# Depthwise convolution: tap split redrawn across the engines, Vector accumulation moved to PSUM, diagonals built early in their own pool

A Trainium2 kernel in Tile, reviewed for correctness before it was run.

## The reference

~~~python
import jax, jax.numpy as jnp
from jax import lax
import numpy as np
D_MODEL = 1024
BATCH = 1
SEQ = 256
DEPTH = 2
CHUNK = 64
N_MIXERS = 2
N_CONV_LAYERS = (DEPTH + 1) // 2
N_MLA_LAYERS = DEPTH // 2
D_FF = 2816
FFN_RES_WEIGHT = 0.5
CONV_WIDTH = 31
N_HEADS = 8
QK_NOPE = 128
QK_ROPE = 64
V_HEAD = 128
Q_LORA = 512
KV_LORA = 256
ROPE_THETA = 10000.0
Q_BLOCK = 128
RMS_EPS = 1e-6
POS_OFFSET_MAX = 65536
kernel_name = "hybrid_conformer_conv_mla_macaron"
def rmsnorm(x, g):
    xf = x.astype(jnp.float32)
    y = xf * lax.rsqrt(jnp.mean(xf * xf, axis=-1, keepdims=True) + RMS_EPS) * g.astype(jnp.float32)
    return y.astype(x.dtype)
def swiglu_ffn(h, w1, w3, w2):
    return (jax.nn.silu(h @ w1) * (h @ w3)) @ w2
def conv_module(h, w_pw1, w_dw, g_norm, w_pw2):
    u = h @ w_pw1
    a, b = jnp.split(u, 2, axis=-1)
    u = a * jax.nn.sigmoid(b)
    u = lax.conv_general_dilated(
        u, w_dw[:, None, :].astype(u.dtype), window_strides=(1,),
        padding=[(CONV_WIDTH - 1, 0)],
        dimension_numbers=("NWC", "WIO", "NWC"),
        feature_group_count=D_MODEL)
    u = jax.nn.silu(rmsnorm(u, g_norm))
    return u @ w_pw2
def apply_rope(x, cos, sin):
    half = x.shape[-1] // 2
    xf = x.astype(jnp.float32)
    x1, x2 = xf[..., :half], xf[..., half:]
    out = jnp.concatenate([x1 * cos - x2 * sin, x2 * cos + x1 * sin], axis=-1)
    return out.astype(x.dtype)
def mla(h, positions, w_a, g_q, g_kv, w_uq, w_ukv, w_o):
    a = h @ w_a
    c_q = rmsnorm(a[..., :Q_LORA], g_q)
    c_kv = rmsnorm(a[..., Q_LORA:Q_LORA + KV_LORA], g_kv)
    k_rope = a[..., Q_LORA + KV_LORA:]
    q = jnp.einsum("bsc,chd->bshd", c_q, w_uq)
    q_nope, q_rope = q[..., :QK_NOPE], q[..., QK_NOPE:]
    kv = jnp.einsum("bsc,chd->bshd", c_kv, w_ukv)
    k_nope, v = kv[..., :QK_NOPE], kv[..., QK_NOPE:]
    inv_freq = ROPE_THETA ** (-2.0 * jnp.arange(QK_ROPE // 2, dtype=jnp.float32) / QK_ROPE)
    ang = positions.astype(jnp.float32)[..., None] * inv_freq
    cos, sin = jnp.cos(ang), jnp.sin(ang)
    q_rope = apply_rope(q_rope, cos[:, :, None, :], sin[:, :, None, :])
    k_rope = apply_rope(k_rope, cos, sin)
    seq = h.shape[1]
    scale = (QK_NOPE + QK_ROPE) ** -0.5
    chunk_id = jnp.arange(seq) // CHUNK
    outs = []
    for blk in range(seq // Q_BLOCK):
        q0, q1 = blk * Q_BLOCK, (blk + 1) * Q_BLOCK
        s = (jnp.einsum("bqhd,bkhd->bhqk", q_nope[:, q0:q1], k_nope[:, :q1],
                        preferred_element_type=jnp.float32)
             + jnp.einsum("bqhr,bkr->bhqk", q_rope[:, q0:q1], k_rope[:, :q1],
                          preferred_element_type=jnp.float32)) * scale
        mask = chunk_id[q0:q1, None] >= chunk_id[None, :q1]
        s = jnp.where(mask[None, None], s, -jnp.inf)
        p = jax.nn.softmax(s, axis=-1).astype(v.dtype)
        outs.append(jnp.einsum("bhqk,bkhd->bqhd", p, v[:, :q1]))
    o = jnp.concatenate(outs, axis=1)
    return o.reshape(o.shape[0], seq, N_HEADS * V_HEAD) @ w_o
def setup_inputs(seed: int = 0) -> dict:
    key = jax.random.key(seed)
    ks = jax.random.split(key, 24)
    f32 = jnp.float32
    def w(k, shape, fan_in):
        return jax.random.normal(k, shape, f32) * (fan_in ** -0.5)
    def gain(k, shape):
        return 1.0 + 0.02 * jax.random.normal(k, shape, f32)
    x = jax.random.normal(ks[0], (BATCH, SEQ, D_MODEL), f32)
    offset = jax.random.randint(ks[1], (BATCH, 1), 0, POS_OFFSET_MAX, dtype=jnp.int32)
    positions = offset + jnp.arange(SEQ, dtype=jnp.int32)[None, :]
    return {
        "x": x,
        "positions": positions,
        "ffn_norm1": gain(ks[2], (DEPTH, D_MODEL)),
        "ffn1_w1": w(ks[3], (DEPTH, D_MODEL, D_FF), D_MODEL),
        "ffn1_w3": w(ks[4], (DEPTH, D_MODEL, D_FF), D_MODEL),
        "ffn1_w2": w(ks[5], (DEPTH, D_FF, D_MODEL), D_FF),
        "mix_norm": gain(ks[6], (DEPTH, D_MODEL)),
        "ffn_norm2": gain(ks[7], (DEPTH, D_MODEL)),
        "ffn2_w1": w(ks[8], (DEPTH, D_MODEL, D_FF), D_MODEL),
        "ffn2_w3": w(ks[9], (DEPTH, D_MODEL, D_FF), D_MODEL),
        "ffn2_w2": w(ks[10], (DEPTH, D_FF, D_MODEL), D_FF),
        "conv_w_pw1": w(ks[11], (N_CONV_LAYERS, D_MODEL, 2 * D_MODEL), D_MODEL),
        "conv_w_dw": w(ks[12], (N_CONV_LAYERS, CONV_WIDTH, D_MODEL), CONV_WIDTH),
        "conv_norm": gain(ks[13], (N_CONV_LAYERS, D_MODEL)),
        "conv_w_pw2": w(ks[14], (N_CONV_LAYERS, D_MODEL, D_MODEL), D_MODEL),
        "mla_w_a": w(ks[15], (N_MLA_LAYERS, D_MODEL, Q_LORA + KV_LORA + QK_ROPE), D_MODEL),
        "mla_q_norm": gain(ks[16], (N_MLA_LAYERS, Q_LORA)),
        "mla_kv_norm": gain(ks[17], (N_MLA_LAYERS, KV_LORA)),
        "mla_w_uq": w(ks[18], (N_MLA_LAYERS, Q_LORA, N_HEADS, QK_NOPE + QK_ROPE), Q_LORA),
        "mla_w_ukv": w(ks[19], (N_MLA_LAYERS, KV_LORA, N_HEADS, QK_NOPE + V_HEAD), KV_LORA),
        "mla_w_o": w(ks[20], (N_MLA_LAYERS, N_HEADS * V_HEAD, D_MODEL), N_HEADS * V_HEAD),
        "final_norm": gain(ks[21], (D_MODEL,)),
    }
def reference(x, positions, ffn_norm1, ffn1_w1, ffn1_w3, ffn1_w2, mix_norm, ffn_norm2,
              ffn2_w1, ffn2_w3, ffn2_w2, conv_w_pw1, conv_w_dw, conv_norm, conv_w_pw2,
              mla_w_a, mla_q_norm, mla_kv_norm, mla_w_uq, mla_w_ukv, mla_w_o, final_norm):
    h = x
    for i in range(DEPTH):
        h = h + FFN_RES_WEIGHT * swiglu_ffn(rmsnorm(h, ffn_norm1[i]), ffn1_w1[i], ffn1_w3[i], ffn1_w2[i])
        m = rmsnorm(h, mix_norm[i])
        j = i // N_MIXERS
        if i % N_MIXERS == 0:
            h = h + conv_module(m, conv_w_pw1[j], conv_w_dw[j], conv_norm[j], conv_w_pw2[j])
        else:
            h = h + mla(m, positions, mla_w_a[j], mla_q_norm[j], mla_kv_norm[j],
                        mla_w_uq[j], mla_w_ukv[j], mla_w_o[j])
        h = h + FFN_RES_WEIGHT * swiglu_ffn(rmsnorm(h, ffn_norm2[i]), ffn2_w1[i], ffn2_w3[i], ffn2_w2[i])
    return rmsnorm(h, final_norm)
_drawn_inputs = setup_inputs
def setup_inputs(seed=0):
    import zlib
    import numpy as np
    out = dict(_drawn_inputs(seed))
    spreads = {}
    factors = {'ffn_norm1': 4.755,
     'mix_norm': 4.206,
     'ffn_norm2': 5.764,
     'conv_norm': 3.963,
     'mla_q_norm': 8.0,
     'mla_kv_norm': 8.0,
     'final_norm': 2.762}
    for name, (base, spread) in spreads.items():
        noise = np.random.default_rng([zlib.crc32(name.encode()), seed]).standard_normal(out[name].shape)
        drawn = base * np.exp(spread * noise) if base else spread * noise
        out[name] = __import__('jax').numpy.asarray(drawn.astype(out[name].dtype))
    for name, factor in factors.items():
        out[name] = (out[name] * factor).astype(out[name].dtype)
    return out
~~~

## The kernel before

This version passed the check below.

~~~python
import math
from contextlib import ExitStack
import numpy as np
import concourse.bass as bass
import concourse.tile as tile
from concourse import mybir
from concourse.masks import make_identity
from concourse._compat import with_exitstack
F32 = mybir.dt.float32
F32R = mybir.dt.float32r
BF16 = mybir.dt.bfloat16
I32 = mybir.dt.int32
AF = mybir.ActivationFunctionType
ALU = mybir.AluOpType
AX = mybir.AxisListType
P = 128
D = 1024
S = 256
NT = S // P
KT = D // P
DFF = 2816
NF = DFF // P
HB = 2048
CHUNK = 64
TAPS = 31
PAD = TAPS - 1
H = 8
NOPE = 128
ROPE = 64
VH = 128
QL = 512
KVL = 256
THETA = 10000.0
EPS = 1e-6
RAW_BUFS = 3
W_BUFS = 4
WARM = 20
WARM_MS = 8
WARM_Z = 10
PIECES = 2
BEHIND = 6
CONV_CHUNKS = ((0, 1), (2, 3), (4, 5), (6, 7))
CONV_POOL = (((0, 17, 31),), ((2, 0, 31), (3, 0, 31)))
CONV_DVE = (((0, 0, 17), (1, 0, 31)), ((4, 0, 31), (7, 7, 31)))
CONV_PE = ((5, 0, 31), (7, 0, 7), (6, 0, 31))
CONV_ORDER = (1, 0, 5, 4, 7, 6, 2, 3)
SCALE = float((NOPE + ROPE) ** -0.5)
GCOL = {}
_n = 0
for _name, _w in (("ffn1_0", 8), ("ffn1_1", 8), ("mix_0", 8), ("mix_1", 8), ("ffn2_0", 8),
                  ("ffn2_1", 8), ("conv", 8), ("q", 4), ("kv", 2)):
    GCOL[_name] = _n
    _n += _w
NG = _n
def _parts(x, n, bits):
    out = []
    for _ in range(n):
        e = math.frexp(x)[1] - bits
        p = math.floor(x * 2.0 ** -e) * 2.0 ** e
        out.append(p)
        x -= p
    return out + [x]
@with_exitstack
def trunk(ctx: ExitStack, tc: tile.TileContext, x, pos, invf, gains, gfin, wdw,
          f1w13, f1w2, f2w13, f2w2, cw1, cw2, wa, wuq, wukv, wo, out):
    nc = tc.nc
    const = ctx.enter_context(tc.tile_pool(name="const", bufs=1))
    rawp = ctx.enter_context(tc.tile_pool(name="raw", bufs=RAW_BUFS))
    wp = ctx.enter_context(tc.tile_pool(name="w", bufs=W_BUFS))
    xp = ctx.enter_context(tc.tile_pool(name="x", bufs=1))
    tmp = ctx.enter_context(tc.tile_pool(name="tmp", bufs=2))
    small = ctx.enter_context(tc.tile_pool(name="small", bufs=4))
    ps = ctx.enter_context(tc.tile_pool(name="ps", bufs=1, space=bass.MemoryType.PSUM))
    n_uid = [0]
    def uid(s):
        n_uid[0] += 1
        return f"{s}_{n_uid[0]}"
    BANKS = {"A": 4, "B": 3, "C": 1}
    def bank(tag, name):
        return ps.tile([P, 512], F32, tag=tag, name=uid(name), bufs=BANKS[tag])
    blocks = []
    for i in range(2):
        for w13, w2 in ((f1w13, f1w2), (f2w13, f2w2)):
            for cc_ in range(6):
                for m in range(2):
                    blocks += [w13[i, m, 2 * cc_ + a_] for a_ in range(2 if cc_ < 5 else 1)]
            blocks += [w2[i, a_] for a_ in range(NF // 2)]
            if w13 is f1w13:
                if i == 0:
                    blocks += [cw1[a_] for a_ in range(8)] + [cw2[a_] for a_ in range(KT // 2)]
                else:
                    blocks += [wa[0], wa[1], wa[2][:, :1280], wa[3][:, :1280]]
                    blocks += [wuq[2], wuq[0], wukv[0], wukv[1], wuq[1]]
                    blocks += [wo[a_] for a_ in range(H // 2)]
    loaded = []
    n_used = [0]
    ahead_of = {}
    def order(ins, first):
        tc.add_manual_dep(ins.ins, first.name, mybir.DependencyInfo(
            mybir.DependencyClass.NoSync, mybir.DependencyReason.DATA), reason="order")
    def behind(ins):
        for first in ahead_of.get(ins.ins.engine, [])[-BEHIND:]:
            order(ins, first)
    def load(src, pieces=1, dmas=1):
        n = src.shape[-1]
        raw = rawp.tile([P, HB], F32, tag="raw", name=uid("raw"))
        hi = wp.tile([P, HB], F32R, tag="hi", name=uid("hi"))
        lo = wp.tile([P, HB], F32R, tag="lo", name=uid("lo"))
        if dmas == 1:
            nc.sync.dma_start(raw[:, :n], src)
        for i in range(pieces):
            c = slice(i * n // pieces, (i + 1) * n // pieces)
            if dmas > 1:
                nc.sync.dma_start(raw[:, c], src[:, c])
            behind(nc.scalar.copy(hi[:, c], raw[:, c]))
            behind(nc.vector.tensor_sub(lo[:, c], raw[:, c], hi[:, c].bitcast(F32)))
        return hi, lo
    def urgent(f):
        def g(*args, **kw):
            traced = nc.cur_bb.bb.instructions
            n = len(traced)
            with tc.high_priority():
                r = f(*args, **kw)
            last = {ins.engine: ins for ins in traced[n:]}
            for engine, ins in last.items():
                ahead_of.setdefault(engine, []).append(ins)
            return r
        return g
    def load_ahead(ahead=W_BUFS - 2):
        while len(loaded) < min(len(blocks), n_used[0] + ahead):
            loaded.append(load(blocks[len(loaded)], *((4, 4) if len(loaded) < 2 else (PIECES, 1))))
    def weights(n=1, more=True):
        out = []
        for _ in range(n):
            n_used[0] += 1
            if more:
                load_ahead()
            else:
                load_ahead(0)
            out.append(loaded[n_used[0] - 1])
        return out
    G = const.tile([P, NG], F32, name="G")
    nc.sync.dma_start(G, gains)
    h = [const.tile([P, D], F32, name=f"h{tb}") for tb in range(NT)]
    ident = const.tile([P, P], F32, name="ident")
    make_identity(nc, ident)
    neghalf = const.tile([P, 1], F32, name="neghalf")
    nc.gpsimd.memset(neghalf, -0.5)
    nc.scalar.activation(const.tile([P, 1], F32, name="silu"), neghalf, AF.Silu)
    still = const.tile([P, 256], BF16, name="still")
    nc.vector.memset(still, 0.0)
    def keep_warm(n, tag="C", after=None):
        b = bank(tag, "warm")
        for _ in range(n):
            mm = nc.tensor.matmul(b[:, :256], still[:, :P], still, start=True, stop=True)
            if after is not None:
                order(mm, after.ins)
    keep_warm(WARM)
    def mm3(o, ah, al, bh, bl, start, stop):
        nc.tensor.matmul(o, ah, bl, start=start, stop=False)
        nc.tensor.matmul(o, ah, bh, start=False, stop=False)
        nc.tensor.matmul(o, al, bh, start=False, stop=stop)
    def tbs(tb):
        return slice(tb * P, (tb + 1) * P)
    def rstd(src, n, name, scale_in=1.0):
        nh = n // 2
        ss = small.tile([P, 2], F32, tag="ss", name=uid("ss"))
        for i in range(2):
            junk = tmp.tile([P, 512], F32, tag="s", name=uid("junk"))
            nc.scalar.activation(junk[:, :nh], src[:, i * nh:(i + 1) * nh], AF.Square, scale=scale_in,
                                 accum_out=ss[:, i:i + 1])
        ms = small.tile([P, 2], F32, tag="ms", name=uid("ms"))
        nc.gpsimd.tensor_tensor(ms[:, 0:1], ss[:, 0:1], ss[:, 1:2], op=ALU.add)
        nc.gpsimd.tensor_scalar(ms[:, 1:2], ms[:, 0:1], 1.0 / n, EPS, op0=ALU.mult, op1=ALU.add)
        r = small.tile([P, 1], F32, tag="r", name=uid(name))
        nc.gpsimd.tensor_tensor(r, ms[:, 1:2], neghalf, op=ALU.pow)
        return r
    def transposed(src, q, n):
        b = bank("B", "tp")
        for j in range(n):
            nc.tensor.transpose(b[:, j * P:(j + 1) * P], src[:, (q + j) * P:(q + j + 1) * P], ident)
        return b
    @urgent
    def split_rows(src, q, n, gcol, dh, dl, tb):
        b = transposed(src, q, n)
        for j in range(n):
            k = q + j
            g = G[:, gcol + k:gcol + k + 1]
            nc.scalar.activation(dh[:, k, tbs(tb)], b[:, j * P:(j + 1) * P], AF.Copy, scale=g)
        for j in range(n):
            k = q + j
            g = G[:, gcol + k:gcol + k + 1]
            nc.vector.scalar_tensor_tensor(dl[:, k, tbs(tb)], b[:, j * P:(j + 1) * P], g,
                                           dh[:, k, tbs(tb)].bitcast(F32), op0=ALU.mult, op1=ALU.subtract)
    class Norm:
        def __init__(self, gname, half=False):
            self.col = GCOL[gname]
            self.half = half
            self.whole = False
            self.xh = xp.tile([P, KT, S], F32R, tag="Xh", name=uid("Xh"))
            self.xl = xp.tile([P, KT, S], F32R, tag="Xl", name=uid("Xl"))
            self.r = [None] * NT
            self.rh = [None] * NT
        def part(self, tb, q):
            split_rows(h[tb], 4 * q, 4, self.col, self.xh, self.xl, tb)
        @urgent
        def rms(self, tb):
            self.r[tb] = rstd(h[tb], D, "R")
            if self.half:
                r = small.tile([P, 1], F32, tag="rh", name=uid("rh"))
                nc.gpsimd.tensor_scalar(r, self.r[tb], 0.5, None, op0=ALU.mult)
                self.rh[tb] = r
        def early(self, i):
            if i == 1:
                self.part(0, 0)
            elif i == 2:
                self.part(0, 1)
                self.rms(0)
            elif i == 3:
                self.part(1, 0)
        def late(self):
            if not self.whole:
                self.part(1, 1)
                self.rms(1)
    class Final:
        def __init__(self, act):
            self.act = act
            self.gf = act.tile([P, D], F32, tag="gf", name="gf")
            nc.sync.dma_start(self.gf, gfin.partition_broadcast(P))
        def rows(self, tb):
            r = rstd(h[tb], D, "R")
            y = []
            for d in range(2):
                c = slice(d * 512, d * 512 + 512)
                t = self.act.tile([P, 512], F32, tag="hg", name=uid("hg"), bufs=4)
                nc.vector.tensor_mul(t, h[tb][:, c], self.gf[:, c])
                y.append(t)
            for d in range(2):
                c = slice(d * 512, d * 512 + 512)
                if d == 0:
                    nc.vector.tensor_scalar(y[d], y[d], r, None, op0=ALU.mult)
                else:
                    nc.scalar.activation(y[d], y[d], AF.Copy, scale=r)
                (nc.sync, nc.scalar)[d].dma_start(out[tbs(tb), c], y[d])
        def early(self, i):
            if i >= 2:
                self.rows(i - 2)
    class Rows:
        def __init__(self, zh, zl, nk):
            self.zh, self.zl, self.nk = zh, zl, nk
            self.o = {(tb, d): bank("A", "o") for tb in range(NT) for d in range(2)}
        def mm(self, part, i, tb, d):
            hi, lo = part
            for j in range(2):
                f = 2 * i + j
                c = slice(j * D + d * 512, j * D + d * 512 + 512)
                mm3(self.o[tb, d], self.zh[:, f, tbs(tb)], self.zl[:, f, tbs(tb)], hi[:, c], lo[:, c],
                    f == 0, f == self.nk - 1)
        def block(self, i):
            part, = weights()
            for tb in range(NT):
                for d in range(2):
                    self.mm(part, i, tb, d)
        def finish(self, rh, make_next, act):
            nb = self.nk // 2
            parts = weights(2)
            @urgent
            def add(tb, d):
                c = slice(d * 512, d * 512 + 512)
                if rh is None:
                    nc.vector.tensor_add(h[tb][:, c], self.o[tb, d], h[tb][:, c])
                else:
                    nc.vector.scalar_tensor_tensor(h[tb][:, c], self.o[tb, d], rh[tb], h[tb][:, c],
                                                   op0=ALU.mult, op1=ALU.add)
            nxt = None
            for i, (tb, d) in enumerate((tb, d) for tb in range(NT) for d in range(2)):
                for a, part in enumerate(parts):
                    self.mm(part, nb - 2 + a, tb, d)
                c = slice(d * 512, d * 512 + 512)
                add(tb, d)
                if nxt is None:
                    nxt = make_next(act)
                nxt.early(i)
            return nxt
    def ffn(X, make_next):
        with tc.tile_pool(name=uid("ffn"), bufs=1) as act:
            return ffn_in(act, X, make_next)
    def ffn_in(act, X, make_next):
        Gh = act.tile([P, NF, S], F32R, tag="Gh", name=uid("Gh"))
        Gl = act.tile([P, NF, S], F32R, tag="Gl", name=uid("Gl"))
        pend = []
        def flush():
            for c, tb, w, g in pend:
                b = transposed(g, 0, w // P)
                f = slice(4 * c, 4 * c + w // P)
                bv = b[:, :w].rearrange("p (j t) -> p j t", t=P)
                nc.scalar.copy(Gh[:, f, tbs(tb)], bv)
                nc.vector.tensor_sub(Gl[:, f, tbs(tb)], bv, Gh[:, f, tbs(tb)].bitcast(F32))
            pend.clear()
        for c in range(6):
            w = 512 if c < 5 else 256
            kn = HB // w
            u = {}
            for m in range(2):
                parts = weights(KT // kn, X.whole or c > 0 or m > 0)
                for tb in range(NT):
                    u[m, tb] = bank("A", "u")
                order = [(k, tb) for k in range(KT) for tb in range(NT)]
                if not (X.whole and c == 0 and m == 0):
                    order.sort(key=lambda t: (t[0] // kn, t[1]))
                if not X.whole and c == 0 and m == 0:
                    order.sort(key=lambda t: t[1])
                for i, (k, tb) in enumerate(order):
                    hi, lo = parts[k // kn]
                    j = k % kn
                    mm3(u[m, tb][:, :w], X.xh[:, k, tbs(tb)], X.xl[:, k, tbs(tb)], hi[:, j * w:(j + 1) * w],
                        lo[:, j * w:(j + 1) * w], k == 0, k == KT - 1)
                    if c == 0 and m == 0 and i == KT - 1:
                        X.late()
                        load_ahead()
                    if m == 0 and i == kn - 1:
                        flush()
            for tb in range(NT):
                s = tmp.tile([P, 512], F32, tag="s", name=uid("s"))
                nc.scalar.activation(s[:, :w], u[0, tb][:, :w], AF.Silu, scale=X.r[tb])
                g = tmp.tile([P, 512], F32, tag="g", name=uid("g"))
                nc.vector.tensor_mul(g[:, :w], s[:, :w], u[1, tb][:, :w])
                pend.append((c, tb, w, g))
        o = Rows(Gh, Gl, NF)
        for i in range(NF // 2 - 2):
            o.block(i)
            if i == 0:
                flush()
        return o.finish(X.rh, make_next, act)
    def conv(X, make_next):
        with tc.tile_pool(name="conv", bufs=1) as act:
            return conv_in(act, X, make_next)
    def conv_in(act, X, make_next):
        dw = const.tile([P, KT, TAPS], F32, name="dw")
        nc.sync.dma_start(dw, wdw)
        ones = const.tile([P, P], F32, name="ones")
        nc.gpsimd.memset(ones, 1.0)
        V = act.tile([P, KT, PAD + S], F32, tag="V", name="V")
        nc.gpsimd.memset(V[:, :, :PAD], 0.0)
        Y = act.tile([P, KT, S], F32, tag="Y", name="Y")
        diag = {}
        nd = 0
        for k, j0, j1 in CONV_PE:
            n = j1 - j0
            diag[k] = act.tile([P, 32 if n == TAPS else n, P], F32, tag=f"diag{nd}", name=uid("diag"))
            nd += 1
        def diagonals(i):
            k, j0, j1 = CONV_PE[i]
            for j in range(j0, j1, 4):
                n = min(4, j1 - j)
                behind(nc.gpsimd.tensor_tensor(diag[k][:, j - j0:j - j0 + n, :],
                                               ident.unsqueeze(1).to_broadcast([P, n, P]),
                                               dw[:, k, j:j + n].unsqueeze(2).to_broadcast([P, n, P]), op=ALU.mult))
        pend = []
        def flush():
            for ks, tb, v in pend:
                n = len(ks)
                b = transposed(v, 0, n)
                nc.scalar.copy(V[:, ks[0]:ks[0] + n, PAD + tb * P:PAD + (tb + 1) * P],
                               b[:, :n * P].rearrange("p (j t) -> p j t", t=P))
            pend.clear()
        @urgent
        def glu(u, n, tb):
            sg = tmp.tile([P, 512], F32, tag="s", name=uid("sg"))
            nc.scalar.activation(sg[:, :n], u[:, n:2 * n], AF.Sigmoid, scale=X.r[tb])
            v = tmp.tile([P, 512], F32, tag="g", name=uid("v"))
            nc.vector.scalar_tensor_tensor(v[:, :n], u[:, :n], X.r[tb], sg[:, :n], op0=ALU.mult, op1=ALU.mult)
            return v
        for i, ks in enumerate(CONV_CHUNKS):
            n = len(ks) * P
            w = 2 * n
            kn = HB // w
            parts = weights(len(ks), i > 0)
            u = [bank("A", "u") for _ in range(NT)]
            for tb in range(NT):
                for k in range(KT):
                    hi, lo = parts[k // kn]
                    j = k % kn
                    mm3(u[tb][:, :w], X.xh[:, k, tbs(tb)], X.xl[:, k, tbs(tb)], hi[:, j * w:(j + 1) * w],
                        lo[:, j * w:(j + 1) * w], k == 0, k == KT - 1)
                if tb == 0:
                    flush()
                    if i == 0:
                        X.late()
                        load_ahead()
                        for d in range(len(CONV_PE)):
                            diagonals(d)
                pend.append((ks, tb, glu(u[tb], n, tb)))
        flush()
        part = {}
        def in_turns(group):
            return sorted((((j - j0) / (j1 - j0), k, j, j == j0) for k, j0, j1 in group for j in range(j0, j1)))
        def taps_dve(group):
            for _, k, j, first in in_turns(group):
                v, w = V[:, k, j:j + S], dw[:, k, j:j + 1]
                if first:
                    nc.vector.tensor_scalar(Y[:, k, :], v, w, None, op0=ALU.mult)
                else:
                    nc.vector.scalar_tensor_tensor(Y[:, k, :], v, w, Y[:, k, :], op0=ALU.mult, op1=ALU.add)
        def taps_pool(group):
            y = {}
            for k, j0, j1 in group:
                y[k] = Y[:, k, :]
                if j1 - j0 < TAPS:
                    y[k] = act.tile([P, S], F32, tag=f"part{k}", name=uid("part"))
                    part[k] = y[k]
            for _, k, j, first in in_turns(group):
                v, w = V[:, k, j:j + S], dw[:, k, j:j + 1]
                if first:
                    nc.scalar.activation(y[k], v, AF.Copy, scale=w)
                else:
                    p = act.tile([P, S], F32, tag="prod", name=uid("prod"), bufs=6)
                    nc.scalar.activation(p, v, AF.Copy, scale=w)
                    nc.gpsimd.tensor_tensor(y[k], y[k], p, op=ALU.add)
        def taps_pe(k, j0, j1):
            b = bank("A", "y")
            for j in range(j0, j1):
                nc.tensor.matmul(b[:, :S], diag[k][:, j - j0, :], V[:, k, j:j + S], start=(j == j0),
                                 stop=(j == j1 - 1))
            if j1 - j0 < TAPS:
                part[k] = b[:, :S]
            else:
                nc.scalar.copy(Y[:, k, :], b[:, :S])
        load_ahead(W_BUFS)
        for item in CONV_PE[:-1]:
            taps_pe(*item)
        for group in CONV_POOL:
            taps_pool(group)
        for group in CONV_DVE:
            taps_dve(group)
        for k, p in part.items():
            nc.vector.tensor_add(Y[:, k, :], Y[:, k, :], p)
        msb = [bank(t, "ms") for t in "CB"]
        for i, k in enumerate(CONV_ORDER):
            if k == CONV_PE[-1][0]:
                taps_pe(*CONV_PE[-1])
            sq = act.tile([P, S], F32, tag="sq", name=uid("sq"), bufs=2)
            nc.scalar.activation(sq, Y[:, k, :], AF.Square)
            for tb in range(NT):
                last = nc.tensor.matmul(msb[tb][:, :1], sq[:, tbs(tb)], ones[:, :1], start=(i == 0),
                                        stop=(i == KT - 1))
        nc.scalar.activation(small.tile([P, 1], F32, tag="silu", name="silu2"), sq[:, :1], AF.Silu)
        keep_warm(WARM_MS, "A", last)
        ms = small.tile([P, NT], F32, tag="msc", name="msc")
        for tb in range(NT):
            nc.vector.tensor_scalar(ms[:, tb:tb + 1], msb[tb][:, :1], 1.0 / D, EPS, op0=ALU.mult, op1=ALU.add)
        rc = small.tile([P, NT], F32, tag="rc", name="rc")
        nc.gpsimd.tensor_tensor(rc, ms, neghalf.to_broadcast([P, NT]), op=ALU.pow)
        rb = bank("C", "rb")
        for tb in range(NT):
            dg = act.tile([P, P], F32, tag="dg", name=uid("dg"), bufs=2)
            nc.vector.tensor_scalar(dg, ident, rc[:, tb:tb + 1], None, op0=ALU.mult)
            last = nc.tensor.matmul(rb[:, tbs(tb)], ones, dg, start=True, stop=True)
        keep_warm(WARM_Z, "A", last)
        Z = act.tile([P, 2 * KT, S], F32R, tag="diag0", name="Z")
        Zh, Zl = Z[:, :KT, :], Z[:, KT:, :]
        for k in range(KT):
            z = act.tile([P, S], F32, tag="prod", name=uid("z"), bufs=6)
            nc.vector.tensor_mul(z, Y[:, k, :], rb[:, :S])
            g = G[:, GCOL["conv"] + k:GCOL["conv"] + k + 1]
            nc.scalar.activation(Zh[:, k, :], z, AF.Silu, scale=g)
            z2 = act.tile([P, S], F32, tag="prod", name=uid("z2"), bufs=6)
            nc.scalar.activation(z2, z, AF.Silu, scale=g)
            nc.vector.tensor_sub(Zl[:, k, :], z2, Zh[:, k, :].bitcast(F32))
        o = Rows(Zh, Zl, KT)
        for i in range(KT // 2 - 2):
            o.block(i)
        return o.finish(None, make_next, act)
    def rope_tables():
        pi = const.tile([P, NT], I32, name="pi")
        nc.sync.dma_start(pi, pos)
        fr = const.tile([P, 32], F32, name="fr")
        nc.sync.dma_start(fr, invf)
        pf = const.tile([P, NT], F32, name="pf")
        nc.vector.tensor_copy(pf, pi)
        ang = const.tile([P, NT, 32], F32, name="ang")
        for tb in range(NT):
            nc.vector.tensor_scalar(ang[:, tb, :], fr, pf[:, tb:tb + 1], None, op0=ALU.mult)
        a = ang.rearrange("p t f -> p (t f)")
        shape = [P, NT * 32]
        magic = 1.5 * 2.0 ** 23
        k = const.tile(shape, F32, name="turns")
        nc.vector.tensor_scalar(k, a, 1.0 / (2 * math.pi), magic, op0=ALU.mult, op1=ALU.add)
        nc.vector.tensor_scalar(k, k, -magic, None, op0=ALU.add)
        kh = const.tile(shape, F32, name="turns_h")
        nc.vector.tensor_scalar(kh, k, 1.0 / 2048, magic, op0=ALU.mult, op1=ALU.add)
        nc.vector.tensor_scalar(kh, kh, -magic, 2048.0, op0=ALU.add, op1=ALU.mult)
        kl = const.tile(shape, F32, name="turns_l")
        nc.vector.tensor_sub(kl, k, kh)
        r = const.tile(shape, F32, name="red")
        nc.vector.tensor_copy(r, a)
        for p in _parts(2 * math.pi, 3, 12):
            for kk in (kh, kl):
                nc.vector.scalar_tensor_tensor(r, kk, -p, r, op0=ALU.mult, op1=ALU.add)
        lim = 3.1415925
        nc.vector.tensor_scalar(r, r, -lim, lim, op0=ALU.max, op1=ALU.min)
        ra = const.tile(shape, F32, name="red_abs")
        nc.vector.tensor_scalar(ra, r, -1.0, None, op0=ALU.mult)
        nc.vector.tensor_max(ra, ra, r)
        nc.vector.tensor_scalar(ra, ra, -1.0, math.pi / 2, op0=ALU.mult, op1=ALU.add)
        cc = const.tile([P, NT, 2, 32], F32, name="cc")
        sn = const.tile([P, NT, 2, 32], F32, name="sn")
        r3 = r.rearrange("p (t f) -> p t f", f=32)
        ra3 = ra.rearrange("p (t f) -> p t f", f=32)
        for i in range(2):
            nc.scalar.activation(cc[:, :, i, :], ra3, AF.Sin)
        nc.scalar.activation(sn[:, :, 0, :], r3, AF.Sin, scale=-1.0)
        nc.scalar.activation(sn[:, :, 1, :], r3, AF.Sin)
        return cc, sn
    def rope(dst, src, n, cc, sn, tb):
        w = n * 64
        t1 = tmp.tile([P, 512], F32, tag="s", name=uid("rp1"))
        t2 = tmp.tile([P, 512], F32, tag="g", name=uid("rp2"))
        a = t1[:, :w].rearrange("p (n i f) -> p n i f", i=2, f=32)
        b = t2[:, :w].rearrange("p (n i f) -> p n i f", i=2, f=32)
        full = [P, n, 2, 32]
        nc.vector.tensor_tensor(a, src, cc[:, tb, :, :].unsqueeze(1).to_broadcast(full), op=ALU.mult)
        for i in range(2):
            nc.vector.tensor_tensor(b[:, :, i, :], src[:, :, 1 - i, :],
                                    sn[:, tb, i, :].unsqueeze(1).to_broadcast([P, n, 32]), op=ALU.mult)
        nc.vector.tensor_add(dst, t1[:, :w], t2[:, :w])
    def mla(X, make_next, cc, sn):
        with tc.tile_pool(name="mla", bufs=1) as act:
            return mla_in(act, X, make_next, cc, sn)
    def mla_in(act, X, make_next, cc, sn):
        R = X.r
        CQ = act.tile([P, H, S], F32R, tag="CQ", name="CQ")
        CQh, CQl = CQ[:, :4, :], CQ[:, 4:, :]
        CKh = act.tile([P, 2, S], F32R, tag="CKh", name="CKh")
        CKl = act.tile([P, 2, S], F32R, tag="CKl", name="CKl")
        KR = act.tile([P, S], F32, tag="KR", name="KR")
        mq = const.tile([P, P], BF16, name="mq")
        nc.gpsimd.memset(mq, 0.0)
        nc.gpsimd.memset(mq[0:1, :CHUNK], 1.0)
        mk = const.tile([P, CHUNK], BF16, name="mk")
        nc.gpsimd.memset(mk, 0.0)
        nc.gpsimd.memset(mk[0:1, :], -1e30)
        def low(parts, w, tb):
            u = bank("A", "a")
            for a in range(2):
                hi, lo = parts[a]
                for j in range(4):
                    k = 4 * a + j
                    mm3(u[:, :w], X.xh[:, k, tbs(tb)], X.xl[:, k, tbs(tb)], hi[:, j * w:(j + 1) * w],
                        lo[:, j * w:(j + 1) * w], k == 0, k == KT - 1)
            return u
        @urgent
        def normed(u, n, tb):
            r2 = rstd(u[:, :n], n, "r2", scale_in=R[tb])
            rr = small.tile([P, 1], F32, tag="rr", name=uid("rr"))
            nc.gpsimd.tensor_tensor(rr, r2, R[tb], op=ALU.mult)
            cn = act.tile([P, n], F32, tag=f"cn{n}", name=uid("cn"), bufs=2)
            nc.vector.tensor_scalar(cn, u[:, :n], rr, None, op0=ALU.mult)
            return cn
        def key_rope(u, tb):
            kx = act.tile([P, 64], F32, tag="kx", name=uid("kx"), bufs=2)
            nc.vector.tensor_scalar(kx, u[:, KVL:KVL + ROPE], R[tb], None, op0=ALU.mult)
            kd = act.tile([P, 2, 64], F32, tag="kd", name=uid("kd"), bufs=2)
            for i in range(2):
                rope(kd[:, i, :], kx.rearrange("p (n i f) -> p n i f", n=1, i=2), 1, cc, sn, tb)
            return kd.rearrange("p i f -> p (i f)")
        parts = weights(2, False)
        cq, ck, kd = [], [], []
        for tb in range(NT):
            u = low(parts, QL, tb)
            if tb == 0:
                X.late()
                load_ahead()
            cq.append(normed(u, QL, tb))
        parts = weights(2)
        for tb in range(NT):
            u = low(parts, KVL + ROPE, tb)
            ck.append(normed(u, KVL, tb))
            kd.append(key_rope(u, tb))
            split_rows(cq[tb], 0, 4, GCOL["q"], CQh, CQl, tb)
        QR = act.tile([P, 4, S], F32, tag="QR", name="QR")
        KN = xp.tile([P, H, S], F32, tag="Xh", name="KN")
        QN = xp.tile([P, H, S], F32, tag="Xl", name="QN")
        VV = act.tile([P, NT, H * VH], F32, tag="VV", name="VV")
        def nope(part, dst, nk, ch, cl, width, h0, heads):
            hi, lo = part
            for i in range(heads[0], heads[1], 2):
                b = bank("A", "nope")
                for e in range(2):
                    for k in range(nk):
                        c = slice(k * width + (i + e) * P, k * width + (i + e + 1) * P)
                        mm3(b[:, e * S:(e + 1) * S], hi[:, c], lo[:, c], ch[:, k, :], cl[:, k, :],
                            k == 0, k == nk - 1)
                nc.scalar.copy(dst[:, h0 + i:h0 + i + 2, :], b.rearrange("p (e t) -> p e t", t=S))
        (hi, lo), = weights()
        qr = []
        for tb in range(NT):
            u = bank("A", "qr")
            for k in range(4):
                mm3(u, CQh[:, k, tbs(tb)], CQl[:, k, tbs(tb)], hi[:, k * 512:(k + 1) * 512],
                    lo[:, k * 512:(k + 1) * 512], k == 0, k == 3)
            if tb == 0:
                for t in range(NT):
                    split_rows(ck[t], 0, 2, GCOL["kv"], CKh, CKl, t)
            q = act.tile([P, 512], F32, tag="cn512", name=uid("qrope"), bufs=2)
            rope(q, u.rearrange("p (n i f) -> p n i f", i=2, f=32), H, cc, sn, tb)
            qr.append(q)
        part, = weights()
        nope(part, QN, 4, CQh, CQl, 512, 0, (0, 4))
        for t in range(NT):
            b = transposed(kd[t], 0, 1)
            nc.scalar.copy(KR[:, tbs(t)], b[:, :P])
        for tb in range(NT):
            b = transposed(qr[tb], 0, 4)
            nc.scalar.copy(QR[:, :, tbs(tb)], b.rearrange("p (j t) -> p j t", t=P))
        kpart, = weights()
        nope(kpart, KN, 2, CKh, CKl, D, 0, (0, H))
        (hi, lo), = weights()
        for tb in range(NT):
            for d in range(2):
                b = bank("A", "v")
                for k in range(2):
                    c = slice(k * D + d * 512, k * D + d * 512 + 512)
                    mm3(b, CKh[:, k, tbs(tb)], CKl[:, k, tbs(tb)], hi[:, c], lo[:, c], k == 0, k == 1)
                nc.scalar.copy(VV[:, tb, d * 512:(d + 1) * 512], b)
        Oh = act.tile([P, H, S], F32R, tag="Oh", name="Oh")
        Ol = act.tile([P, H, S], F32R, tag="CQ", name="Ol")
        def scores(hd):
            half = slice(64 * (hd % 2), 64 * (hd % 2) + 64)
            b = bank("B", "sc")
            sc = {0: b[:, :P], 1: b[:, P:P + S]}
            for qb in range(NT):
                n = (qb + 1) * P
                nc.tensor.matmul(sc[qb], QN[:, hd, tbs(qb)], KN[:, hd, :n], start=True, stop=False)
                nc.tensor.matmul(sc[qb], QR[half, hd // 2, tbs(qb)], KR[half, :n], start=False, stop=False)
                nc.tensor.matmul(sc[qb][:, n - CHUNK:n], mq, mk, start=False, stop=True)
            return softmax(sc)
        @urgent
        def softmax(sc):
            nm = small.tile([P, NT], F32, tag="nm", name=uid("nm"))
            sm = small.tile([P, NT], F32, tag="sm", name=uid("sm"))
            pr = act.tile([P, 3 * P], F32, tag="pr", name=uid("pr"), bufs=3)
            pn = {0: pr[:, :P], 1: pr[:, P:]}
            for qb in range(NT):
                nc.vector.reduce_max(nm[:, qb:qb + 1], sc[qb], axis=AX.X)
            nc.vector.tensor_scalar(nm, nm, -SCALE, None, op0=ALU.mult)
            for qb in range(NT):
                nc.scalar.activation(pn[qb], sc[qb], AF.Exp, scale=SCALE, bias=nm[:, qb:qb + 1],
                                     accum_out=sm[:, qb:qb + 1])
            nc.vector.reciprocal(sm, sm)
            for qb in range(NT):
                nc.vector.tensor_scalar(pn[qb], pn[qb], sm[:, qb:qb + 1], None, op0=ALU.mult)
            return pr
        def probs(pr):
            b = transposed(pr, 0, 3)
            pt = act.tile([P, 3 * P], F32, tag="ptT", name=uid("ptT"), bufs=2)
            nc.scalar.copy(pt, b[:, :3 * P])
            return pt
        def values(hd, pt):
            b = bank("C", "pv")
            nc.tensor.matmul(b[:, :S], VV[:, 0, hd * VH:(hd + 1) * VH], pt[:, :S], start=True, stop=False)
            nc.tensor.matmul(b[:, P:S], VV[:, 1, hd * VH:(hd + 1) * VH], pt[:, S:], start=False, stop=True)
            nc.scalar.copy(Oh[:, hd, :], b[:, :S])
            nc.vector.tensor_sub(Ol[:, hd, :], b[:, :S], Oh[:, hd, :].bitcast(F32))
        pr, pt = {}, {}
        pr[0] = scores(0)
        part, = weights()
        nope(part, QN, 4, CQh, CQl, 512, 4, (0, 2))
        pr[1] = scores(1)
        nope(part, QN, 4, CQh, CQl, 512, 4, (2, 4))
        o = Rows(Oh, Ol, H)
        for i in range(2, H + 3):
            if i < H:
                pr[i] = scores(i)
            if i - 2 < H:
                pt[i - 2] = probs(pr[i - 2])
            if i - 3 in pt:
                values(i - 3, pt[i - 3])
            if i in (6, 8):
                o.block((i - 6) // 2)
        return o.finish(None, make_next, act)
    X = Norm("ffn1_0", half=True)
    for q in range(2):
        for tb in range(NT):
            c = slice(q * 512, q * 512 + 512)
            nc.sync.dma_start(h[tb][:, c], x[tbs(tb), c])
            X.part(tb, q)
        ahead_of.clear()
        load_ahead(q + 1)
    for tb in range(NT):
        X.rms(tb)
    ahead_of.clear()
    X.whole = True
    X = ffn(X, lambda act: Norm("mix_0"))
    X = conv(X, lambda act: Norm("ffn2_0", half=True))
    X = ffn(X, lambda act: Norm("ffn1_1", half=True))
    X = ffn(X, lambda act: Norm("mix_1"))
    cc, sn = rope_tables()
    X = mla(X, lambda act: Norm("ffn2_1", half=True), cc, sn)
    ffn(X, Final)
def _layout(x, positions, ffn_norm1, ffn1_w1, ffn1_w3, ffn1_w2, mix_norm, ffn_norm2,
            ffn2_w1, ffn2_w3, ffn2_w2, conv_w_pw1, conv_w_dw, conv_norm, conv_w_pw2,
            mla_w_a, mla_q_norm, mla_kv_norm, mla_w_uq, mla_w_ukv, mla_w_o, final_norm):
    c = np.ascontiguousarray
    def cols(w, width):
        k, n = w.shape
        return c(w.reshape(k // P, P, n // width, width).transpose(2, 1, 0, 3)).reshape(n // width, P, -1)
    def up(w):
        a = cols(w[:, :2560], 512).reshape(5, P, 2, HB).transpose(0, 2, 1, 3).reshape(10, P, HB)
        b = cols(w[:, 2560:], 256)
        return np.concatenate([a, b])
    def rows(w):
        k, n = w.shape
        return c(w.reshape(k // (2 * P), 2, P, n).transpose(0, 2, 1, 3)).reshape(k // (2 * P), P, 2 * n)
    def halves(w):
        k, n = w.shape
        return c(w.reshape(2, k // (2 * P), P, n).transpose(0, 2, 1, 3)).reshape(2, P, -1)
    g = lambda v: v.reshape(-1, P).T
    gains = c(np.concatenate([g(ffn_norm1[0]), g(ffn_norm1[1]), g(mix_norm[0]), g(mix_norm[1]),
                              g(ffn_norm2[0]), g(ffn_norm2[1]), g(conv_norm[0]), g(mla_q_norm[0]),
                              g(mla_kv_norm[0])], axis=1))
    cw1 = []
    for ks in CONV_CHUNKS:
        n = len(ks)
        w = conv_w_pw1[0].reshape(KT, P, 2, KT, P)[:, :, :, ks[0]:ks[0] + n, :]
        cw1.append(w.reshape(n, KT // n, P, 2 * n * P).transpose(0, 2, 1, 3).reshape(n, P, HB))
    wa = mla_w_a[0]
    waq = halves(wa[:, :QL])
    wak = halves(wa[:, QL:])
    wak = np.concatenate([wak, np.zeros((2, P, HB - wak.shape[2]), wak.dtype)], axis=2)
    uq = mla_w_uq[0]
    uqn = cols(c(uq[:, :, :NOPE]).reshape(QL, H * NOPE), 512)
    uqr = cols(c(uq[:, :, NOPE:]).reshape(QL, H * ROPE), 512)
    ukv = mla_w_ukv[0]
    ukv2 = [cols(c(ukv[:, :, s]).reshape(KVL, D), D) for s in (slice(0, NOPE), slice(NOPE, None))]
    invf = (THETA ** (-2.0 * np.arange(ROPE // 2) / ROPE)).astype(np.float32)
    return {
        "x": c(x[0]),
        "pos": c(positions[0].reshape(NT, P).T),
        "invf": c(np.broadcast_to(invf, (P, ROPE // 2))),
        "gains": gains,
        "gfin": c(final_norm),
        "wdw": c(conv_w_dw[0].reshape(TAPS, KT, P).transpose(2, 1, 0)),
        "f1w13": np.stack([np.stack([up(ffn1_w1[i]), up(ffn1_w3[i])]) for i in range(2)]),
        "f1w2": np.stack([rows(ffn1_w2[i]) for i in range(2)]),
        "f2w13": np.stack([np.stack([up(ffn2_w1[i]), up(ffn2_w3[i])]) for i in range(2)]),
        "f2w2": np.stack([rows(ffn2_w2[i]) for i in range(2)]),
        "cw1": np.concatenate(cw1),
        "cw2": rows(conv_w_pw2[0]),
        "wa": np.concatenate([waq, wak]),
        "wuq": np.concatenate([uqn, uqr]),
        "wukv": np.concatenate(ukv2),
        "wo": rows(mla_w_o[0]),
    }
def build(shapes):
    import concourse.bacc as _bacc
    nc = _bacc.Bacc("TRN2", target_bir_lowering=False, num_devices=1)
    args = [nc.dram_tensor(f"in_{n}", s, mybir.dt.from_np(np.dtype(d)), kind="ExternalInput").ap()
            for n, s, d in shapes]
    out = nc.dram_tensor("out", (S, D), F32, kind="ExternalOutput").ap()
    with tile.TileContext(nc, schedule_with_timeline_sim=True) as tc:
        trunk(tc, *args, out)
    return nc
def kernel(**inputs):
    from concourse.bass_utils import run_bass_kernel_spmd as _run
    arrays = _layout(**{k: np.asarray(v) for k, v in inputs.items()})
    nc = build([(n, a.shape, a.dtype) for n, a in arrays.items()])
    r = _run(nc, [{f"in_{n}": a for n, a in arrays.items()}], core_ids=[0])
    return r.results[0]["out"].reshape(1, S, D)
~~~

## The change

The change rebalances the 31-tap depthwise convolution over TensorE, VectorE and the ScalarE/GpSimd pair. Channel blocks 5 and 7 are each split between two of these and joined at the end. VectorE now runs two alternating accumulation chains in PSUM banks instead of one chain in `Y`. The diagonal tap matrices move to a separate pool and are built during the first FFN, and the transposes into `V` become urgent and are issued one at a time, so that all engines start their taps sooner.

~~~diff
--- before.py
+++ after.py
@@ -39,12 +39,12 @@
 WARM_Z = 10
 PIECES = 2
 BEHIND = 6
 CONV_CHUNKS = ((0, 1), (2, 3), (4, 5), (6, 7))
-CONV_POOL = (((0, 17, 31),), ((2, 0, 31), (3, 0, 31)))
-CONV_DVE = (((0, 0, 17), (1, 0, 31)), ((4, 0, 31), (7, 7, 31)))
-CONV_PE = ((5, 0, 31), (7, 0, 7), (6, 0, 31))
-CONV_ORDER = (1, 0, 5, 4, 7, 6, 2, 3)
+CONV_DVE = (((0, 0, 31), (2, 0, 31)), ((5, 0, 8), (7, 11, 31)))
+CONV_POOL = ((1, 0, 31), (3, 0, 31), (5, 8, 31))
+CONV_PE = ((4, 0, 31), (6, 0, 31), (7, 0, 11))
+CONV_ORDER = (0, 2, 1, 4, 3, 6, 5, 7)
 SCALE = float((NOPE + ROPE) ** -0.5)
 GCOL = {}
 _n = 0
 for _name, _w in (("ffn1_0", 8), ("ffn1_1", 8), ("mix_0", 8), ("mix_1", 8), ("ffn2_0", 8),
@@ -335,36 +335,21 @@
     def conv(X, make_next):
         with tc.tile_pool(name="conv", bufs=1) as act:
             return conv_in(act, X, make_next)
     def conv_in(act, X, make_next):
-        dw = const.tile([P, KT, TAPS], F32, name="dw")
-        nc.sync.dma_start(dw, wdw)
         ones = const.tile([P, P], F32, name="ones")
         nc.gpsimd.memset(ones, 1.0)
         V = act.tile([P, KT, PAD + S], F32, tag="V", name="V")
         nc.gpsimd.memset(V[:, :, :PAD], 0.0)
         Y = act.tile([P, KT, S], F32, tag="Y", name="Y")
-        diag = {}
-        nd = 0
-        for k, j0, j1 in CONV_PE:
-            n = j1 - j0
-            diag[k] = act.tile([P, 32 if n == TAPS else n, P], F32, tag=f"diag{nd}", name=uid("diag"))
-            nd += 1
-        def diagonals(i):
-            k, j0, j1 = CONV_PE[i]
-            for j in range(j0, j1, 4):
-                n = min(4, j1 - j)
-                behind(nc.gpsimd.tensor_tensor(diag[k][:, j - j0:j - j0 + n, :],
-                                               ident.unsqueeze(1).to_broadcast([P, n, P]),
-                                               dw[:, k, j:j + n].unsqueeze(2).to_broadcast([P, n, P]), op=ALU.mult))
         pend = []
+        @urgent
         def flush():
-            for ks, tb, v in pend:
-                n = len(ks)
-                b = transposed(v, 0, n)
-                nc.scalar.copy(V[:, ks[0]:ks[0] + n, PAD + tb * P:PAD + (tb + 1) * P],
-                               b[:, :n * P].rearrange("p (j t) -> p j t", t=P))
-            pend.clear()
+            ks, tb, v = pend.pop(0)
+            n = len(ks)
+            b = transposed(v, 0, n)
+            nc.scalar.copy(V[:, ks[0]:ks[0] + n, PAD + tb * P:PAD + (tb + 1) * P],
+                           b[:, :n * P].rearrange("p (j t) -> p j t", t=P))
         @urgent
         def glu(u, n, tb):
             sg = tmp.tile([P, 512], F32, tag="s", name=uid("sg"))
             nc.scalar.activation(sg[:, :n], u[:, n:2 * n], AF.Sigmoid, scale=X.r[tb])
@@ -382,64 +367,77 @@
                     hi, lo = parts[k // kn]
                     j = k % kn
                     mm3(u[tb][:, :w], X.xh[:, k, tbs(tb)], X.xl[:, k, tbs(tb)], hi[:, j * w:(j + 1) * w],
                         lo[:, j * w:(j + 1) * w], k == 0, k == KT - 1)
-                if tb == 0:
-                    flush()
-                    if i == 0:
-                        X.late()
-                        load_ahead()
-                        for d in range(len(CONV_PE)):
-                            diagonals(d)
+                    if k == 3 and pend:
+                        flush()
+                if i == 0 and tb == 0:
+                    X.late()
+                    load_ahead()
                 pend.append((ks, tb, glu(u[tb], n, tb)))
-        flush()
         part = {}
-        def in_turns(group):
-            return sorted((((j - j0) / (j1 - j0), k, j, j == j0) for k, j0, j1 in group for j in range(j0, j1)))
         def taps_dve(group):
-            for _, k, j, first in in_turns(group):
+            banks = [bank(t, "acc") for t in "CB"]
+            for i, (k, j0, j1) in enumerate(group):
+                c = slice(i * S, (i + 1) * S)
+                out = Y[:, k, :]
+                if j1 - j0 < TAPS:
+                    out = act.tile([P, S], F32, tag=f"part{k}", name=uid("part"))
+                    part.setdefault(k, []).append(out)
+                for j in range(j0, j1):
+                    v, w = V[:, k, j:j + S], dw[:, k, j:j + 1]
+                    acc = banks[(j - j0) % 2][:, c]
+                    if j - j0 < 2:
+                        nc.vector.tensor_scalar(acc, v, w, None, op0=ALU.mult)
+                    else:
+                        nc.vector.scalar_tensor_tensor(out if j == j1 - 1 else acc, v, w, acc,
+                                                       op0=ALU.mult, op1=ALU.add)
+                nc.vector.tensor_add(out, banks[(j1 - j0) % 2][:, c], out)
+        def taps_pool(k, j0, j1):
+            y = Y[:, k, :]
+            if j1 - j0 < TAPS:
+                y = act.tile([P, S], F32, tag=f"part{k}", name=uid("part"))
+                part.setdefault(k, []).append(y)
+            for j in range(j0, j1):
                 v, w = V[:, k, j:j + S], dw[:, k, j:j + 1]
-                if first:
-                    nc.vector.tensor_scalar(Y[:, k, :], v, w, None, op0=ALU.mult)
-                else:
-                    nc.vector.scalar_tensor_tensor(Y[:, k, :], v, w, Y[:, k, :], op0=ALU.mult, op1=ALU.add)
-        def taps_pool(group):
-            y = {}
-            for k, j0, j1 in group:
-                y[k] = Y[:, k, :]
-                if j1 - j0 < TAPS:
-                    y[k] = act.tile([P, S], F32, tag=f"part{k}", name=uid("part"))
-                    part[k] = y[k]
-            for _, k, j, first in in_turns(group):
-                v, w = V[:, k, j:j + S], dw[:, k, j:j + 1]
-                if first:
-                    nc.scalar.activation(y[k], v, AF.Copy, scale=w)
+                if j == j0:
+                    nc.scalar.activation(y, v, AF.Copy, scale=w)
                 else:
                     p = act.tile([P, S], F32, tag="prod", name=uid("prod"), bufs=6)
                     nc.scalar.activation(p, v, AF.Copy, scale=w)
-                    nc.gpsimd.tensor_tensor(y[k], y[k], p, op=ALU.add)
+                    nc.gpsimd.tensor_tensor(y, y, p, op=ALU.add)
         def taps_pe(k, j0, j1):
             b = bank("A", "y")
             for j in range(j0, j1):
                 nc.tensor.matmul(b[:, :S], diag[k][:, j - j0, :], V[:, k, j:j + S], start=(j == j0),
                                  stop=(j == j1 - 1))
-            if j1 - j0 < TAPS:
-                part[k] = b[:, :S]
+            return b[:, :S]
+        def whole(k, y):
+            if k in part:
+                for p in part[k]:
+                    nc.vector.tensor_add(Y[:, k, :], y, p)
+                    y = Y[:, k, :]
             else:
-                nc.scalar.copy(Y[:, k, :], b[:, :S])
+                nc.scalar.copy(Y[:, k, :], y)
         load_ahead(W_BUFS)
-        for item in CONV_PE[:-1]:
-            taps_pe(*item)
-        for group in CONV_POOL:
-            taps_pool(group)
-        for group in CONV_DVE:
-            taps_dve(group)
-        for k, p in part.items():
-            nc.vector.tensor_add(Y[:, k, :], Y[:, k, :], p)
-        msb = [bank(t, "ms") for t in "CB"]
+        while len(pend) > 1:
+            flush()
+        taps_dve(CONV_DVE[0])
+        for item in CONV_POOL:
+            taps_pool(*item)
+        whole(CONV_PE[0][0], taps_pe(*CONV_PE[0]))
+        flush()
+        taps_dve(CONV_DVE[1])
+        for k in sorted(set(part) - {k for k, _, _ in CONV_PE}):
+            nc.vector.tensor_add(Y[:, k, :], part[k][0], part[k][1])
+        last_y = {}
+        msb = None
         for i, k in enumerate(CONV_ORDER):
-            if k == CONV_PE[-1][0]:
-                taps_pe(*CONV_PE[-1])
+            for item in CONV_PE[1:]:
+                if item[0] == k:
+                    whole(k, taps_pe(*item))
+            if msb is None:
+                msb = [bank(t, "ms") for t in "CB"]
             sq = act.tile([P, S], F32, tag="sq", name=uid("sq"), bufs=2)
             nc.scalar.activation(sq, Y[:, k, :], AF.Square)
             for tb in range(NT):
                 last = nc.tensor.matmul(msb[tb][:, :1], sq[:, tbs(tb)], ones[:, :1], start=(i == 0),
@@ -456,9 +454,9 @@
             dg = act.tile([P, P], F32, tag="dg", name=uid("dg"), bufs=2)
             nc.vector.tensor_scalar(dg, ident, rc[:, tb:tb + 1], None, op0=ALU.mult)
             last = nc.tensor.matmul(rb[:, tbs(tb)], ones, dg, start=True, stop=True)
         keep_warm(WARM_Z, "A", last)
-        Z = act.tile([P, 2 * KT, S], F32R, tag="diag0", name="Z")
+        Z = act.tile([P, 2 * KT, S], F32R, tag="Z", name="Z")
         Zh, Zl = Z[:, :KT, :], Z[:, KT:, :]
         for k in range(KT):
             z = act.tile([P, S], F32, tag="prod", name=uid("z"), bufs=6)
             nc.vector.tensor_mul(z, Y[:, k, :], rb[:, :S])
@@ -678,8 +676,21 @@
                 values(i - 3, pt[i - 3])
             if i in (6, 8):
                 o.block((i - 6) // 2)
         return o.finish(None, make_next, act)
+    dw = const.tile([P, KT, TAPS], F32, name="dw")
+    diag = {}
+    apart = ExitStack()
+    dpool = apart.enter_context(tc.tile_pool(name="diag", bufs=1))
+    def diagonals():
+        nc.sync.dma_start(dw, wdw)
+        for k, j0, j1 in CONV_PE:
+            diag[k] = dpool.tile([P, j1 - j0, P], F32, name=f"diag{k}")
+            for j in range(j0, j1, 4):
+                n = min(4, j1 - j)
+                nc.gpsimd.tensor_tensor(diag[k][:, j - j0:j - j0 + n, :],
+                                        ident.unsqueeze(1).to_broadcast([P, n, P]),
+                                        dw[:, k, j:j + n].unsqueeze(2).to_broadcast([P, n, P]), op=ALU.mult)
     X = Norm("ffn1_0", half=True)
     for q in range(2):
         for tb in range(NT):
             c = slice(q * 512, q * 512 + 512)
@@ -690,10 +701,12 @@
     for tb in range(NT):
         X.rms(tb)
     ahead_of.clear()
     X.whole = True
+    diagonals()
     X = ffn(X, lambda act: Norm("mix_0"))
     X = conv(X, lambda act: Norm("ffn2_0", half=True))
+    apart.close()
     X = ffn(X, lambda act: Norm("ffn1_1", half=True))
     X = ffn(X, lambda act: Norm("mix_1"))
     cc, sn = rope_tables()
     X = mla(X, lambda act: Norm("ffn2_1", half=True), cc, sn)
~~~

## The check

The check is the build for the chip, then a run in the instruction-level simulator with its race detector on. The run must end, and the outputs must be finite and agree with the reference within bounds. The ways it can end:

A. it passes
B. a data race: two accesses to the same memory (SBUF, PSUM or DRAM) that nothing orders, a PSUM bank conflict among them
C. a semaphore race: a wait that different increments can meet, or an increment or clear that is not ordered with a wait and can change what the wait sees
D. deadlock or hang: instructions wait on each other for ever, whether the build finds the cycle, the simulator stops, or the run times out
E. NaN or inf turns up in an output or on the way
F. wrong values: finite, but they differ from the reference by more than the check allows
G. a read of memory that was never written or still holds another tile's data, or an access out of bounds
H. the build refuses the kernel: no space, an operand or instruction that the hardware rules do not allow, or a check of the builder such as low-precision accumulation
I. the chip stops the program with an error

## The review, before the run

**SBUF slots in the conv pool (least trusted).** The pool is opened with `tc.tile_pool(name="conv", bufs=1)`. Both `taps_dve` and `taps_pool` allocate a partial result with `act.tile([P, S], F32, tag=f"part{k}", name=uid("part"))` and no `bufs=`. The name is unique, but the tag decides the slot.

Block 5 appears twice: `(5, 8, 31)` in `CONV_POOL` (23 taps) and `(5, 0, 8)` in `CONV_DVE[1]` (8 taps). Both are shorter than `TAPS`, so two tiles carry tag `part5` and share one slot.

- `taps_pool(5, 8, 31)` is traced first. Its `nc.scalar.activation(y, v, AF.Copy, scale=w)` takes the slot.
- `taps_dve(CONV_DVE[1])` first writes its own `out` at `j == 7`, so that write waits for the slot.
- The last reader of the first tile is `nc.vector.tensor_add(Y[:, k, :], part[k][0], part[k][1])`, with k = 5 because `{5, 7} - {4, 6, 7} = {5}`.
- That add also reads `part[5][1]`, the tile still waiting for the slot.

The first tile is released only after the add. The add needs the second tile, and the second tile needs the release. No reordering breaks this cycle. The previous version had a single `part0` tile and its other partial stayed in a PSUM bank, so one slot per tag sufficed. Block 7 is safe: one `part7` tile from VectorE, the other half in an "A" bank.

**SBUF capacity.** Per partition:
- const about 14176, raw 24576, w 65536, x 16384, tmp 8192, small 1280: 130144 in all.
- The diag pool holds 73 matrices of 512 bytes, or 37376, and now lives through FFN and conv.
- FFN adds `Gh` and `Gl`, 45056, for 212576.
- Conv adds V 9152, Y 8192, Z 16384, sq 2048, dg 1024, prod 6144 and two part tags 2048, for 212512.

The Trainium skill's SBUF page leaves about 208 KiB, or 212992, so both fit with under 500 bytes to spare. A second `part5` slot would not fit by this count.

**PSUM.** BANKS is 4 + 3 + 1 = 8.
- `taps_dve` takes one "C" and one "B" bank per group. Group 0 is done with "C" before group 1 needs it.
- `msb` takes "C" and "B" after group 1, and `rb` after `msb`. No cycle here.
- VectorE reads one PSUM tensor per instruction (`acc`, with `v` in SBUF), and writes are fp32.

**Two-chain arithmetic.** The last tap writes `out` from bank (n-1)%2, and the closing add reads bank n%2. For n = 31, 8 and 20 that is always the other chain. Tap coverage is complete: block 5 is 0–8 plus 8–31, and block 7 is 0–11 plus 11–31. The other six blocks run 0–31, each on one engine or on the ScalarE/GpSimd pair.

**`V` and `pend`.** Each trip after the first pops one entry at `k == 3` and appends one, so exactly one is left after the loop. The `while` does nothing, and the final `flush()` writes chunk (6, 7), tb 1, before any tap on blocks 6 or 7. Taps on blocks 0–5 have their data. The PAD columns are still zeroed by `memset`.

**Diagonals.** `diagonals()` loads `dw` before the multiplies that read it. Each matrix is fully written over `j0..j1`. `apart.close()` follows conv, in nesting order. `Z` has its own tag, so it no longer reuses diagonal memory.

**Order and numerics.** `CONV_ORDER` lists all eight blocks, with 6 and 7 computed by `taps_pe` just before use. Regrouped fp32 sums change only rounding. Semaphores are generated by the framework, so a data or semaphore race is unlikely.

Every other suspicion closes on a line of code. The shared `part5` slot does not, and the build should find it as a scheduling deadlock.

A 4%, B 1%, C 1%, D 86%, E 0%, F 1%, G 1%, H 6%, I 0%.

Forecast: D

## The result

The version deadlocked.

~~~text
DeadlockException: Deadlock detected!
Tile raw_429_2733 (needed by I-2736, InstDMACopy from kernel.py::110) is waiting for a slot of tag 'raw' of pool 'raw' (bufs=3); all of that tag's slots are held by raw_397_2546, raw_400_2554, raw_426_2725.
Tile hi_398_2547 (needed by I-2550, InstTensorCopy from kernel.py::115) is waiting for a slot of tag 'hi' of pool 'w' (bufs=4); all of that tag's slots are held by hi_250_1846, hi_253_1854, hi_264_1928, hi_267_1936.
Tile ms_360_2331 (needed by I-2335, InstMatmult from kernel.py::443) is waiting for a slot of tag 'C' of pool 'ps' (bufs=1); all of that tag's slots are held by acc_356_2296.
Tile part_358_2298 (needed by I-2306, InstTensorScalarPtr from kernel.py::392) is waiting for a slot of tag 'part5' of pool 'conv' (bufs=1); all of that tag's slots are held by part_331_2191.
Tile sq_364_2341 (needed by I-2342, InstActivation from kernel.py::441) is waiting for a slot of tag 'sq' of pool 'conv' (bufs=2); all of that tag's slots are held by sq_362_2333, sq_363_2337.
If the tiles on a line above must be live at the same time, raise bufs= for their tag or give some of them another tag.
  line 780, in kernel: nc = build([(n, a.shape, a.dtype) for n, a in arrays.items()])
  line 774, in build: with tile.TileContext(nc, schedule_with_timeline_sim=True) as tc:
~~~

## The repair

A later version passed the same check. Against the failing version:

~~~diff
--- before.py
+++ after.py
@@ -380,9 +380,6 @@
             for i, (k, j0, j1) in enumerate(group):
                 c = slice(i * S, (i + 1) * S)
                 out = Y[:, k, :]
-                if j1 - j0 < TAPS:
-                    out = act.tile([P, S], F32, tag=f"part{k}", name=uid("part"))
-                    part.setdefault(k, []).append(out)
                 for j in range(j0, j1):
                     v, w = V[:, k, j:j + S], dw[:, k, j:j + 1]
                     acc = banks[(j - j0) % 2][:, c]
@@ -395,8 +392,8 @@
         def taps_pool(k, j0, j1):
             y = Y[:, k, :]
             if j1 - j0 < TAPS:
-                y = act.tile([P, S], F32, tag=f"part{k}", name=uid("part"))
-                part.setdefault(k, []).append(y)
+                y = act.tile([P, S], F32, name=uid("part"))
+                part[k] = y
             for j in range(j0, j1):
                 v, w = V[:, k, j:j + S], dw[:, k, j:j + 1]
                 if j == j0:
@@ -411,11 +408,10 @@
                 nc.tensor.matmul(b[:, :S], diag[k][:, j - j0, :], V[:, k, j:j + S], start=(j == j0),
                                  stop=(j == j1 - 1))
             return b[:, :S]
-        def whole(k, y):
-            if k in part:
-                for p in part[k]:
-                    nc.vector.tensor_add(Y[:, k, :], y, p)
-                    y = Y[:, k, :]
+        def whole(k, j0, j1):
+            y = taps_pe(k, j0, j1)
+            if j1 - j0 < TAPS:
+                nc.vector.tensor_add(Y[:, k, :], y, Y[:, k, :])
             else:
                 nc.scalar.copy(Y[:, k, :], y)
         load_ahead(W_BUFS)
@@ -424,17 +420,16 @@
         taps_dve(CONV_DVE[0])
         for item in CONV_POOL:
             taps_pool(*item)
-        whole(CONV_PE[0][0], taps_pe(*CONV_PE[0]))
+        whole(*CONV_PE[0])
         flush()
         taps_dve(CONV_DVE[1])
-        for k in sorted(set(part) - {k for k, _, _ in CONV_PE}):
-            nc.vector.tensor_add(Y[:, k, :], part[k][0], part[k][1])
-        last_y = {}
+        for k, p in part.items():
+            nc.vector.tensor_add(Y[:, k, :], p, Y[:, k, :])
         msb = None
         for i, k in enumerate(CONV_ORDER):
             for item in CONV_PE[1:]:
                 if item[0] == k:
-                    whole(k, taps_pe(*item))
+                    whole(*item)
             if msb is None:
                 msb = [bank(t, "ms") for t in "CB"]
             sq = act.tile([P, S], F32, tag="sq", name=uid("sq"), bufs=2)
~~~

## Which parts matter

Each of these was run through the same check:

- only the part of the repair at lines 383 to 385 (from `if j1 - j0 < TAPS:`) of the failing version: was refused by the build ("IndexError: list index out of range /   line 772, in build: trunk(tc, *args, out) /   line 704, in trunk: X = conv(X, lambda act: Norm("ffn2_0", half=True))")

## Why

**The fault.** Two live tiles share one slot. Block 5 is split between `CONV_POOL` as `(5, 8, 31)` and `CONV_DVE[1]` as `(5, 0, 8)`. Both pieces are shorter than `TAPS`. `taps_pool` and `taps_dve` therefore each allocate with `tag=f"part{k}"`, both get tag `part5`, and the conv pool has `bufs=1`.

**The tiles in code order.** The name counter can be counted through.
- The last load before the taps gives `hi_267` and its `lo`, 268.
- `taps_dve(CONV_DVE[0])` takes two banks, 269 and 270.
- `taps_pool` for blocks 1 and 3 takes 30 `prod` tiles each, 271 to 330.
- The next number is block 5's `part_331`. Its 22 products are 332 to 353, then come the TensorE bank at 354 and the `flush` bank at 355.
- `taps_dve(CONV_DVE[1])` starts at `acc_356` and 357, and allocates `part_358` for block 5.

So the holder, `part_331`, is the ScalarE/GpSimd half, and the waiter, `part_358`, is the VectorE half.

**The cycle.** VectorE first writes `part_358` at its last tap, `out if j == j1 - 1 else acc`. That matches the InstTensorScalarPtr I-2306 at line 392. The write needs the slot of `part_331`. The final reader of `part_331` comes later in the code: `nc.vector.tensor_add(Y[:, k, :], part[k][0], part[k][1])` with k = 5. That add also reads `part[5][1]`, which is `part_358`. The release waits for the add, the add for the second tile, and the second tile for the release. Reordering cannot break this. The tool prints the waiter, the instruction that needs it and the holder, but not the holder's last reader; the add comes from the code.

**The other lines of the message follow from this.**
- `acc_356` holds tag `C`, because block 5's closing add reads it (8 % 2 = 0) after the blocked tap. `ms_360` waits for it.
- The `sq` tiles 362 and 363 are read by the `ms` matmuls, so `sq_364` waits.
- The four `hi` slots fit the `cw2` weights, which are used only after the norm. The raw buffers queue behind them.

**What the repair does.** It removes the second tile rather than adding a slot. Lines 383 to 385 go, so VectorE's partial sums land directly in `Y[:, k, :]`. One `part` tile remains, and `nc.vector.tensor_add(Y[:, k, :], p, Y[:, k, :])` joins it. This cures the cycle.

The run of parts shows that deleting lines 383 to 385 alone is not enough. The build then stops with "IndexError: list index out of range". By the code, `part[5]` has one entry and the old join still reads `part[k][1]`. The join must change with the allocation.

The new `whole` belongs to the same move. Block 7's VectorE partial also sits in `Y` now, and the old `whole` would find no entry for 7 and overwrite it with `nc.scalar.copy(Y[:, k, :], y)` (not run).

**What has nothing to do with the deadlock.** Removing `last_y = {}` drops an unused name. Dropping the tag in `taps_pool` is tidying once a single partial tile exists; storing `part[k] = y` instead of a list goes with the new join, which adds `p` directly. Block 7's own `part7` tile does not appear in the message.

**Not settled.** Giving the two halves different tags, or raising `bufs` for `part5`, would also break the cycle as reasoned (not run). Either costs another 1024 bytes per partition, and whether that fits is not shown.

## On a chip

The fault would not reach a chip: the slot deadlock is raised while the kernel is built, so no program exists to run. This rests on the tool message, whose trace ends at the `with tile.TileContext(...)` line in `build`.

## The review in hindsight

The forecast was right, and the tool's `part5` line names the very wait the review described. The deciding step was to read `tag=f"part{k}"` rather than the unique name, note that block 5 appears in both `CONV_POOL` and `CONV_DVE[1]`, and then ask when the first tile is last read. Finding that one `tensor_add` reads both tiles turned a shared slot into a cycle rather than a mere wait.

The PSUM line "No cycle here" also holds. The `C` wait in the message is downstream of `part5`, not a cycle of its own. The reading that the `while` loop flushes nothing agrees with the name counter, which leaves no room for a `tp` bank before `part_331`.

One sentence is loose. "The previous version had a single `part0` tile and its other partial stayed in a PSUM bank" is true of the whole version but not of block 0. Block 0's VectorE half went straight into `Y[:, 0, :]`; the PSUM partial belonged to block 7. Stating that would have pointed at the shape the repair took.

## What to carry to other kernels

When work on one item is split between two helpers, check whether both build the same tag from the item's index, and compare the tiles live together with `bufs`. A later tile that must be read by the same instruction as an earlier tile of the same one-slot tag is a deadlock. In a long deadlock message, look for the line whose holder and waiter meet in one instruction; here the other lines were queues behind it. When removing such a tile, change every place that joins the pieces as well, since deleting the allocation lines alone did not build here.
